# A change to a kernel

A Trainium2 kernel in raw Bass. Each change is traced through the code before it is run; then its result is given, and at the end why.

## The inputs

From the reference program:

~~~python
D_MODEL = 1024
BATCH = 1
SEQ = 256
DEPTH = 1
POOL_WINDOWS = (2, 4, 8, 16)
POOL_GROUPS = len(POOL_WINDOWS)
POOL_GROUP_W = 128
POOL_W = POOL_GROUPS * POOL_GROUP_W
GDN_HEADS = 8
GDN_DK = 128
GDN_DV = 128
GDN_W = GDN_HEADS * GDN_DK
GDN_CONV = 4
GDN_CHUNK = 64
N_BRANCH = 2
IN_SPLITS = (POOL_W,
             POOL_W + 3 * GDN_W,
             POOL_W + 4 * GDN_W,
             POOL_W + 4 * GDN_W + GDN_HEADS,
             POOL_W + 4 * GDN_W + 2 * GDN_HEADS)
IN_W = POOL_W + 4 * GDN_W + 2 * GDN_HEADS + N_BRANCH * D_MODEL
N_EXPERTS = 32
TOP_K = 4
EXPERT_HIDDEN = D_MODEL
SWIGLU_LIMIT = 7.0
SWIGLU_ALPHA = 1.702
MOE_BLOCK = 128
RMS_EPS = 1e-6
ADA_INIT_SCALE = 0.5
kernel_name = "hybrid_pool_gdn_moe_adaln"
_drawn_inputs = setup_inputs
def setup_inputs(seed: int = 0) -> dict:
    key = jax.random.key(seed)
    ks = jax.random.split(key, 26)
    L, D = DEPTH, D_MODEL
    nrm = lambda k, shape: jax.random.normal(k, shape, jnp.float32)
    fan = lambda k, shape, fan_in: nrm(k, shape) * fan_in ** -0.5
    dt = jnp.exp(jax.random.uniform(ks[11], (L, GDN_HEADS), jnp.float32,
                                    minval=math.log(1e-3), maxval=math.log(1e-1)))
    return {
        "x": nrm(ks[0], (BATCH, SEQ, D)),
        "c": nrm(ks[1], (BATCH, D)),
        "ada_w": fan(ks[2], (L, D, 6 * D), D) * ADA_INIT_SCALE,
        "ada_b": 0.01 * nrm(ks[3], (L, 6 * D)),
        "norm_mix_g": 1.0 + 0.05 * nrm(ks[4], (L, D)),
        "norm_ffn_g": 1.0 + 0.05 * nrm(ks[5], (L, D)),
        "w_in": fan(ks[6], (L, D, IN_W), D),
        "conv_w": fan(ks[7], (L, GDN_CONV, 3 * GDN_W), GDN_CONV),
        "pool_w": fan(ks[8], (L, POOL_GROUPS, POOL_GROUP_W, POOL_GROUP_W), POOL_GROUP_W),
        "pool_scale": 1.0 + 0.05 * nrm(ks[9], (L, POOL_W)),
        "a_log": jnp.log(jax.random.uniform(ks[10], (L, GDN_HEADS), jnp.float32, minval=1.0, maxval=16.0)),
        "dt_bias": dt + jnp.log(-jnp.expm1(-dt)),
        "gdn_norm_g": 1.0 + 0.05 * nrm(ks[12], (L, GDN_DV)),
        "w_pool_out": fan(ks[13], (L, POOL_W, D), POOL_W),
        "w_gdn_out": fan(ks[14], (L, GDN_W, D), GDN_W),
        "w_out": fan(ks[15], (L, D, D), D),
        "router_w": fan(ks[16], (L, D, N_EXPERTS), D),
        "router_b": 0.01 * nrm(ks[17], (L, N_EXPERTS)),
        "exp_w1": fan(ks[18], (L, N_EXPERTS, D, 2 * EXPERT_HIDDEN), D),
        "exp_b1": 0.01 * nrm(ks[19], (L, N_EXPERTS, 2 * EXPERT_HIDDEN)),
        "exp_w2": fan(ks[20], (L, N_EXPERTS, EXPERT_HIDDEN, D), EXPERT_HIDDEN),
        "exp_b2": 0.01 * nrm(ks[21], (L, N_EXPERTS, D)),
        "final_norm_g": 1.0 + 0.05 * nrm(ks[22], (D,)),
    }
def setup_inputs(seed=0):
    import zlib
    import numpy as np
    out = dict(_drawn_inputs(seed))
    spreads = {}
    factors = {'ada_b': 3.364,
     'norm_mix_g': 3.447,
     'pool_scale': 5.152,
     'a_log': 3.572,
     'gdn_norm_g': 7.455,
     'router_b': 49.232,
     'exp_b1': 64.0,
     'exp_b2': 64.0,
     'norm_ffn_g': 8.0}
    for name, (base, spread) in spreads.items():
        noise = np.random.default_rng([zlib.crc32(name.encode()), seed]).standard_normal(out[name].shape)
        drawn = base * np.exp(spread * noise) if base else spread * noise
        out[name] = __import__('jax').numpy.asarray(drawn.astype(out[name].dtype))
    for name, factor in factors.items():
        out[name] = (out[name] * factor).astype(out[name].dtype)
    return out
~~~

## The kernel

This version passes the check below. Parts that the changes do not touch are left out, as marked.

~~~python
from contextlib import ExitStack
import numpy as np
import concourse.bass as bass
from concourse import mybir
F32 = mybir.dt.float32
I32 = mybir.dt.int32
U32 = mybir.dt.uint32
ALU = mybir.AluOpType
ACT = mybir.ActivationFunctionType
AX = mybir.AxisListType
P = 128
D = 1024
S = 256
T = S // P
KC = D // P
HEADS = 8
HG = 4
HALF = P // 2
LEVELS = (2, 4, 8, 16, 32, 64)
WINDOWS = (2, 4, 8, 16)
POOL_W = 512
GDN_W = 1024
TAPS = 4
E = 32
TOPK = 4
SLOTS = 64
MAX_BLOCKS = E + TOPK * S // SLOTS
RING = 6
CW = 512
EPS = 1e-6
LIMIT = 7.0
ALPHA = 1.702
COL_POOL = 0
COL_QKV = POOL_W
COL_Z = COL_QKV + 3 * GDN_W
COL_BA = COL_Z + GDN_W
COL_GATE = COL_BA + 2 * HEADS
ROW_ADA_B = 0
ROW_C = 48
ROW_G1 = 56
ROW_G2 = 64
ROW_POOL = 72
ROW_GDN = 76
ROWS = 77
CONST = {}
# ... lines 46 to 52 left out
CONST_W = _at
# ... lines 54 to 57 left out
    def put(name, a):
        o, w = CONST[name]
        c[:, o:o + w] = a
# ... lines 61 to 81 left out
def program(nc, x, c, ada_w, ada_b, norm_mix_g, norm_ffn_g, w_in, conv_w, pool_w, pool_scale, a_log,
            dt_bias, gdn_norm_g, w_pool_out, w_gdn_out, w_out, router_w, router_b, exp_w1, exp_b1,
            exp_w2, exp_b2, final_norm_g, const, out):
    with ExitStack() as ctx:
        ctx.enter_context(nc.allow_non_contiguous_dma(reason="small parameter rows"))
        def sb(name, shape, dt=F32):
            return ctx.enter_context(nc.sbuf_tensor(name, shape, dt))
        def sem(name):
            return ctx.enter_context(nc.semaphore(name))
        ring = sb("ring", [P, RING, KC, CW])
        consts = sb("consts", [P, CONST_W])
        region_x = sb("region_x", [P, 2048])
        region_h = sb("region_h", [P, 2048])
        qkv = sb("qkv", [P, 24, S])
# ... lines 96 to 98 left out
        cols = sb("cols", [P, ROWS])
        conv_cols = sb("conv_cols", [P, TAPS, 24])
        mod = sb("mod", [P, 48])
        scale1 = sb("scale1", [P, KC])
        scale2 = sb("scale2", [P, KC])
        c_act = sb("c_act", [P, KC])
        rw = sb("rw", [P, KC, E])
        rb = sb("rb", [P, E])
        stat = sb("stat", [P, 2, 4])
# ... lines 108 to 110 left out
        small = sb("small", [P, 48])
        blocks_i = sb("blocks_i", [1, 2 * P + 1], I32)
        def const_tile(name):
            o, w = CONST[name]
            return consts[:, o:o + w]
        ident = const_tile("ident")
        ones = const_tile("ones")
        def over_heads(tile):
            return tile.unsqueeze(1).to_broadcast([P, HG, P])
        def per_head(a):
            return a.unsqueeze(2).to_broadcast([P, HG, P])
        xt = region_x[:, :].rearrange("p (t d) -> p t d", t=T)
        hT = region_h[:, :].rearrange("p (c s) -> p c s", c=KC)
# ... lines 124 to 132 left out
        wba = work[:, 8704:8832].rearrange("p (c n) -> p c n", c=KC)
        rows = work[:, 8832:8960]
        conv_rows = work[:, 8960:9088]
        ada_sum = region_z[:, :, :].rearrange("p (b a h) s -> p b a (h s)", b=2, a=2)
        def matrices(tensor, i):
            return tensor[:, i * 1024:(i + 1) * 1024].rearrange("p (t h n) -> p t h n", t=T, h=HG)
        decay = matrices(region_x, 0)
# ... lines 140 to 152 left out
        def take(n, parts=P):
            nonlocal m
            a = work[0:parts, m:m + n]
            m += n
            return a
# ... lines 158 to 191 left out
        bank = [ctx.enter_context(nc.psum_tensor(f"bank{i}", [P, 512], F32)) for i in range(8)]
        def pair(i):
            return bank[i][:, :].rearrange("p (a s) -> p a s", a=2)
        def quad(i):
            return bank[i][:, :].rearrange("p (h n) -> p h n", h=HG)
        const_in = sem("const_in")
        rows_in = sem("rows_in")
        x_in = sem("x_in")
        early_in = sem("early_in")
        b_in = sem("b_in")
        fin_in = sem("fin_in")
        out_done = sem("out_done")
        landed = [sem(f"landed{i}") for i in range(RING)]
        used = [sem(f"used{i}") for i in range(RING)]
        vec_chain = sem("vec_chain")
        pe_rows = sem("pe_rows")
        vec_cols = sem("vec_cols")
        act_c = sem("act_c")
        act_xsq = sem("act_xsq")
        act_xrms = sem("act_xrms")
        vec_xn = sem("vec_xn")
        pe_xT = sem("pe_xT")
        vec_adastep = sem("vec_adastep")
        vec_ada = sem("vec_ada")
        pe_ada = sem("pe_ada")
        vec_hT = sem("vec_hT")
# ... lines 218 to 322 left out
        vec_out = sem("vec_out")
        def cut(w, lo, n=CW):
            return w[0, :, lo:lo + n].rearrange("(c p) n -> p c n", p=P)
        def slot_as(i, c):
            return ring[:, i, :, :].rearrange("p c n -> p (c n)").rearrange("p (c n) -> p c n", c=c)
        chunks = [("ada", cut(ada_w, CW * i)) for i in range(4)]
        for i in range(6):
            chunks += [("qkv", cut(w_in, COL_QKV + CW * i)), ("ada2", cut(ada_w, CW * (4 + i)))]
        chunks += [("ada2", cut(ada_w, CW * 10)), ("pool", cut(w_in, COL_POOL)), ("ada2", cut(ada_w, CW * 11))]
# ... lines 332 to 334 left out
        chunks += [("gate1", cut(w_in, COL_GATE + D + CW * i)) for i in range(2)]
        chunks += [("gdn_out", cut(w_gdn_out, CW * i)) for i in range(2)]
        chunks += [("w_out", cut(w_out, CW * i)) for i in range(2)]
        chunk_no = {}
        for n, (kind, _) in enumerate(chunks):
            chunk_no.setdefault(kind, []).append(n)
        USES = len(chunks) // RING
# ... lines 342 to 344 left out
        def w_slot(n, j, k):
            return ring[:, n % RING, k, j * P:(j + 1) * P]
        block = ctx.enter_context(nc.Block())
        def further_blocks(eng, body):
            eng.wait_ge(vec_route, 1)
            count = eng.value_load(blocks_i[0:1, 2 * P:2 * P + 1], min_val=E, max_val=MAX_BLOCKS)
            with eng.Fori(1, count) as n:
                body(n)
            return count
        def at_least(eng, sem_, value):
            if not isinstance(value, int) or value > 0:
                eng.wait_ge(sem_, value)
        def expert_of(eng, n):
            return eng.value_load(blocks_i[0:1, bass.ds(n, 1)], min_val=0, max_val=E - 1)
        def start_of(eng, n):
            return eng.value_load(blocks_i[0:1, bass.ds(n + P, 1)], min_val=0, max_val=S - SLOTS)
        @block.sync
        def _(sp):
            sp.dma_start(rows[ROW_C:ROW_C + 8, :], c.rearrange("b (r n) -> (b r) n", n=P)).then_inc(rows_in, 16)
            sp.dma_start(rows[ROW_ADA_B:ROW_ADA_B + 48, :],
                         ada_b.rearrange("l (r n) -> (l r) n", n=P)).then_inc(rows_in, 16)
            sp.dma_start(consts[:, :], const).then_inc(const_in, 16)
            for t in range(T):
                sp.dma_start(xt[:, t, :], x[0, t * P:(t + 1) * P, :]).then_inc(x_in, 16)
            sp.wait_ge(rows_in, 16 * 10)
            for n, (kind, src) in enumerate(chunks):
                if n >= RING:
                    sp.wait_ge(used[n % RING], n // RING)
                dst = slot_as(n % RING, 4) if kind == "pool_out" else ring[:, n % RING, :, :]
                sp.dma_start(dst, src).then_inc(landed[n % RING], 16)
            def stream(n):
                e = 0 if isinstance(n, int) else expert_of(sp, n)
                for s in range(RING):
                    src = w1_dram[e, :, 2 * s:2 * s + 2, :] if s < 4 else w2_dram[e, s - 4]
                    sp.wait_ge(used[s], n + USES)
                    sp.dma_start(slot_as(s, 2), src).then_inc(landed[s], 16)
            stream(0)
            further_blocks(sp, stream)
            for t in range(T):
                sp.wait_ge(vec_out, t + 1)
                sp.dma_start(out[0, t * P:(t + 1) * P, :], fin[:, t, :]).then_inc(out_done, 16)
            sp.wait_ge(out_done, 16 * T)
        @block.gpsimd
        def _(pool):
            pool.dma_start(pw, pool_w[0].rearrange("g p n -> p g n")).then_inc(early_in, 16)
            pool.dma_start(wba, cut(w_in, COL_BA, 2 * HEADS)).then_inc(early_in, 16)
            pool.dma_start(small[:, 0:8], dt_bias[0].partition_broadcast(P)).then_inc(early_in, 16)
            pool.dma_start(small[:, 8:16], a_log[0].partition_broadcast(P)).then_inc(early_in, 16)
            pool.dma_start(rb[:, :], router_b[0].partition_broadcast(P)).then_inc(early_in, 16)
            pool.dma_start(rw[:, :, :], router_w[0].rearrange("(c p) n -> p c n", p=P)).then_inc(early_in, 16)
            for i in range(8):
                pool.wait_ge(act_silu, i + 1)
                src = qkv[:, 2 * i:2 * i + 2, :].rearrange("p a s -> p (a s)")
                nc.gpsimd.tensor_tensor(sq[:, i, :], src, src, ALU.mult).then_inc(pool_sq, 1)
            for g in range(2):
                for t in range(T):
                    b = 2 * g + t
                    pool.wait_ge(act_decay, b + 1)
                    nc.gpsimd.tensor_tensor(decay[:, t], decay[:, t], over_heads(const_tile("strict")), ALU.mult)
                    nc.gpsimd.tensor_tensor(decayT[:, t], decayT[:, t], over_heads(const_tile("causal")),
                                            ALU.mult).then_inc(pool_decay, 1)
                for t in range(T):
                    b = 2 * g + t
                    pool.wait_ge(vec_l, b + 1)
                    nc.gpsimd.tensor_tensor(inv[:, t], decay[:, t], over_heads(const_tile("off1")),
                                            ALU.mult).then_inc(pool_off, 1)
                    pool.wait_ge(vec_lT, b + 1)
                    nc.gpsimd.tensor_tensor(invT[:, t], lT[:, t], over_heads(const_tile("off1T")),
                                            ALU.mult).then_inc(pool_off, 1)
                for i, s in enumerate(LEVELS):
                    for t in range(T):
                        if i:
                            pool.wait_ge(pe_prod, 12 * g + 2 * (i - 1) + t + 1)
                        nc.gpsimd.tensor_tensor(off[:, t], lT[:, t], over_heads(const_tile(f"off{s}T")),
                                                ALU.mult).then_inc(pool_off, 1)
            pool.wait_ge(vec_w, 2)
            for b in range(4):
                pool.wait_ge(vec_o, b + 1)
                nc.gpsimd.tensor_tensor(o_sq[:, b, :], o_flat[:, b, :], o_flat[:, b, :], ALU.mult).then_inc(pool_osq, 1)
            for i in range(2):
                at = slice(i * SLOTS, i * SLOTS + E)
                pool.dma_start(b1_rows[at, :], exp_b1[0][:, i * D:(i + 1) * D]).then_inc(b_in, 16)
                pool.dma_start(b2_rows[at, :], exp_b2[0][:, i * 512:(i + 1) * 512]).then_inc(b_in, 16)
            pool.dma_start(fin_g, final_norm_g.partition_broadcast(P)).then_inc(fin_in, 16)
        @block.scalar
        def _(act):
            for j in range(TAPS):
                act.dma_start(conv_rows[24 * j:24 * j + 24, :],
                              conv_w[0, j, :].rearrange("(r n) -> r n", n=P)).then_inc(rows_in, 16)
            for row, src, n in ((ROW_G1, norm_mix_g, 8), (ROW_G2, norm_ffn_g, 8), (ROW_POOL, pool_scale, 4),
                                (ROW_GDN, gdn_norm_g, 1)):
                act.dma_start(rows[row:row + n, :], src.rearrange("l (r n) -> (l r) n", n=P)).then_inc(rows_in, 16)
            act.wait_ge(vec_cols, 1)
            nc.scalar.activation(c_act[:, :], cols[:, ROW_C:ROW_C + 8], ACT.Silu).then_inc(act_c, 1)
            act.wait_ge(x_in, 16 * T)
            for t in range(T):
                nc.scalar.activation(region_y[:, 4 * t:4 * t + 4, :].rearrange("p c s -> p (c s)"), xt[:, t, :],
                                     ACT.Square, accum_out=stat[:, 0, t:t + 1]).then_inc(act_xsq, 1)
            act.wait_ge(act_xsq, 2)
            act.wait_ge(vec_cols, 2)
            nc.scalar.activation(stat[:, 0, 2:4], stat[:, 0, 0:2], ACT.Sqrt, scale=1.0 / D,
                                 bias=small[:, 16:17]).then_inc(act_xrms, 1)
            for i in range(12):
                act.wait_ge(vec_conv, i + 1)
                a = qkv[:, 2 * i:2 * i + 2, :]
                nc.scalar.activation(a, a, ACT.Silu).then_inc(act_silu, 1)
            act.wait_ge(pe_ba, 1)
            act.wait_ge(vec_ba, 1)
            nc.scalar.activation(heads_in[:, BETA], bank[4][:, 0:32].rearrange("p (t n) -> p t n", t=T)[:, :, 0:8],
                                 ACT.Sigmoid).then_inc(act_ba, 1)
            for i in range(4):
                if i == 2:
                    act.wait_ge(vec_ba, 2)
                    nc.scalar.activation(heads_in[:, EMAG], heads_in[:, MAG], ACT.Exp, scale=-1.0)
                    nc.scalar.activation(small[:, 24:32], small[:, 8:16], ACT.Exp).then_inc(act_ba, 1)
                act.wait_ge(pe_pair, 14 + i + 1)
                nc.scalar.activation(region_y[:, 2 * i:2 * i + 2, :], pair((14 + i) % 4),
                                     ACT.Sigmoid).then_inc(act_pair, 1)
            act.wait_ge(pe_ssq, 1)
            nc.scalar.activation(norms, bank[4][0:2 * HEADS, 0:S], ACT.Sqrt, scale=const_tile("qscale")[0:2 * HEADS, :],
                                 bias=small[0:2 * HEADS, 17:18]).then_inc(act_norm, 1)
            act.wait_ge(vec_g, 2)
            nc.scalar.activation(heads_in[:, EG:KDF + 1], heads_in[:, EG:KDF + 1], ACT.Exp).then_inc(act_ba, 1)
            def z_copy(i):
                act.wait_ge(pe_z, i + 1)
                nc.scalar.activation(region_z[:, 2 * i:2 * i + 2, :], pair(7), ACT.Silu).then_inc(act_z, 1)
            def gate1_copy(i):
                act.wait_ge(pe_gate1, i + 1)
                nc.scalar.activation(gate1[:, 2 * i:2 * i + 2, :], pair(6 + i % 2), ACT.Sigmoid).then_inc(act_gate1, 1)
            for g in range(2):
                for t in range(T):
# ... lines 476 to 481 left out
                for i in range(len(LEVELS)):
                    for t in range(T):
                        act.wait_ge(pe_prod, 12 * g + 2 * i + t + 1)
                        nc.scalar.activation(prod[:, t], quad(3 * t + 1), ACT.Copy).then_inc(act_prod, 1)
                for t in range(T):
                    act.wait_ge(pe_uw, 2 * g + t + 1)
                    nc.scalar.activation(vb[:, t], quad(3 * t), ACT.Copy).then_inc(act_u, 1)
                if g:
                    gate1_copy(0)
# ... lines 491 to 522 left out
            def gathered(m):
                act.wait_ge(pe_gather, m + 1)
                at_least(act, pe_xturn, m)
                nc.scalar.activation(x_nat, bank[3][:, :], ACT.Copy).then_inc(act_xnat, 1)
            def turned_x(m):
                act.wait_ge(pe_xturn, m + 1)
                nc.scalar.activation(xT.rearrange("p c a s -> p (c a s)"), bank[3][:, :], ACT.Copy).then_inc(act_xT, 1)
            def turned_act(n, b):
                act.wait_ge(pe_actT, 2 * n + b + 1)
                nc.scalar.activation(actT[:, b].rearrange("p c a s -> p (c a s)"), bank[b][:, 0:256],
                                     ACT.Copy).then_inc(act_actT, 1)
            def serve(n):
                for b in range(2):
                    act.wait_ge(vec_glu, 2 * n + b + 1)
                    at_least(act, vec_act, 2 * n + b - 1)
                    nc.scalar.activation(sig[:, b, :], glu[:, b, :], ACT.Sigmoid, scale=ALPHA).then_inc(act_sig, 1)
                gathered(n + 1)
                act.wait_ge(pe_selT, n + 1)
                nc.scalar.activation(wselT, bank[2][:, 0:T * P], ACT.Copy).then_inc(act_selT, 1)
                turned_act(n, 0)
                turned_x(n + 1)
                turned_act(n, 1)
# ... lines 545 to 548 left out
            for i in range(4):
                act.wait_ge(vec_fin, i + 1)
                nc.scalar.activation(fin_sq[:, i // 2, (i % 2) * 512:(i % 2 + 1) * 512],
                                     fin[:, i // 2, (i % 2) * 512:(i % 2 + 1) * 512], ACT.Square,
                                     accum_out=stat[:, 0, i:i + 1]).then_inc(act_fin, 1)
            for t in range(T):
                act.wait_ge(vec_rms, 2 * t + 1)
                nc.scalar.activation(stat[:, 1, t:t + 1], stat[:, 1, t:t + 1], ACT.Sqrt, scale=1.0 / D,
                                     bias=small[:, 16:17]).then_inc(act_rms, 1)
        @block.tensor
        def _(pe):
            def arrived(n):
                pe.wait_ge(landed[n % RING], 16 * (n // RING + 1))
            done_chunk = []
            def free_slot(n):
                done_chunk.append(n)
            def carry(mm):
                if done_chunk:
                    mm.then_inc(used[done_chunk.pop() % RING], 1)
            def project(out_ap, n, j, rhs, kc=KC, w=None):
                for k in range(kc):
                    mm = nc.tensor.matmul(out_ap, w(k) if w else w_slot(n, j, k), rhs[:, k, :],
                                          start=(k == 0), stop=(k == kc - 1))
                    if k == 0:
                        carry(mm)
                return mm
            pe.wait_ge(const_in, 16)
            pe.wait_ge(rows_in, 16 * 10)
            nc.tensor.transpose(bank[6][:, 0:ROWS], rows[0:ROWS, :], ident[0:ROWS, 0:ROWS])
            nc.tensor.transpose(bank[6][:, 128:128 + 96], conv_rows[0:96, :], ident[0:96, 0:96]).then_inc(pe_rows, 1)
            pe.wait_ge(vec_xn, 2)
            for f in range(KC):
                for t in range(T):
                    mm = nc.tensor.transpose(pair(f // 2)[:, f % 2, t * P:(t + 1) * P],
                                             xt[:, t, f * P:(f + 1) * P], ident)
            mm.then_inc(pe_xT, 1)
            def ada_columns(n, out_ap):
                pe.wait_ge(vec_ada, n + 1)
                slot = (chunk_no["ada"] + chunk_no["ada2"])[n] % RING
                for j in range(4):
                    mm = nc.tensor.matmul(out_ap[:, j:j + 1], ada_sum[:, n % 2, 0, j * P:(j + 1) * P],
                                          ones[:, 0:1], start=True, stop=True)
                    if j == 0:
                        mm.then_inc(used[slot], 1)
                mm.then_inc(pe_ada, 1)
            for n in range(4):
                ada_columns(n, bank[5][:, 4 * n:4 * n + 4])
            pe.wait_ge(vec_hT, 1)
            released = {}
            for i in range(12):
                released[i] = (vec_conv, i + 1)
# ... lines 600 to 603 left out
            def pair_of(i, n, j, rhs, kc=KC, w=None):
                if i >= 4:
                    pe.wait_ge(*released[i - 4])
                for a in range(2):
                    mm = project(pair(i % 4)[:, a, :], n, j + a, rhs, kc, w and (lambda k, a=a: w(k, a)))
                mm.then_inc(pe_pair, 1)
                return mm
            def ada2_columns(m):
                ada_columns(4 + m, bank[7][:, 4 * m:4 * m + 4])
            for i in range(12):
                n = chunk_no["qkv"][i // 2]
                arrived(n)
# ... lines 616 to 663 left out
            def pool_out_pair(i):
                pair_of(18 + i, n, 0, y_pool, 4, lambda k, a: wp[:, k, (2 * i + a) * P:(2 * i + a + 1) * P])
# ... lines 666 to 679 left out
            def z_pair(i):
                n = chunk_no["z"][i // 2]
                arrived(n)
                pe.wait_ge(*((act_z, i) if i else (vec_mod2, 1)))
                for a in range(2):
                    mm = project(pair(7)[:, a, :], n, 2 * (i % 2) + a, hT)
                mm.then_inc(pe_z, 1)
                if i % 2:
                    free_slot(n)
            def gate1_pair(i):
                n = chunk_no["gate1"][i // 2]
                arrived(n)
                if i == 1:
                    pe.wait_ge(act_z, 4)
                if i > 1:
                    pe.wait_ge(act_gate1, i - 1)
                for a in range(2):
                    mm = project(pair(6 + i % 2)[:, a, :], n, 2 * (i % 2) + a, hT)
                mm.then_inc(pe_gate1, 1)
                if i % 2:
                    free_slot(n)
# ... lines 701 to 794 left out
            def tail_pair(i, n, b, rhs):
                for a in range(2):
                    mm = project(pair(b)[:, a, :], n, 2 * (i % 2) + a, rhs)
                mm.then_inc(pe_tail, 1)
                if i % 2:
                    free_slot(n)
# ... lines 801 to 860 left out
                mm = nc.tensor.matmul(bank[5][:, t * E:(t + 1) * E], const_tile("before"), mask[:, t, :],
                                      start=True, stop=(t == 0))
# ... lines 863 to 868 left out
            def gather(m):
                pe.wait_ge(vec_sel, m + 1)
                at_least(pe, act_xT, m)
                for t in range(T):
                    for h in range(2):
                        mm = nc.tensor.matmul(bank[3][h * SLOTS:(h + 1) * SLOTS, :], sel[:, t, :],
                                              h2[:, t, h * 512:(h + 1) * 512], start=(t == 0), stop=(t == T - 1))
                mm.then_inc(pe_gather, 1)
            def turn_x(m):
                pe.wait_ge(act_xnat, m + 1)
                for c in range(4):
                    mm = nc.tensor.transpose(bank[3][:, c * P:(c + 1) * P], x_nat[:, c * P:(c + 1) * P], ident)
                mm.then_inc(pe_xturn, 1)
            def turn_act(n, b):
                pe.wait_ge(vec_act, 2 * n + b + 1)
                for c in range(2):
                    mm = nc.tensor.transpose(bank[b][:, c * P:(c + 1) * P], act_nat[:, b, c * P:(c + 1) * P], ident)
                mm.then_inc(pe_actT, 1)
            def bias(n):
                pe.wait_ge(act_xT, n + 1)
                pe.wait_ge(vec_onehot, n + 1)
                for h in range(2):
                    for b in range(2):
                        nc.tensor.matmul(bank[b][h * SLOTS:(h + 1) * SLOTS, :], onehot[b * SLOTS:b * SLOTS + E, :],
                                         b1_rows[b * SLOTS:b * SLOTS + E, h * 512:(h + 1) * 512],
                                         start=True, stop=False)
            def hidden(n, q, i, b):
                c = 2 * q + i
                for h in range(2):
                    lo = b * D + h * 512
                    mm = nc.tensor.matmul(bank[b][h * SLOTS:(h + 1) * SLOTS, :], xT[:, c % 4, c // 4, :],
                                          slot_as(q, 2)[:, i, lo:lo + 512], start=False, stop=(c == KC - 1))
                return mm
# ... lines 902 to 915 left out
            def w2_chunk(n, b):
                pe.wait_ge(act_actT, 2 * n + b + 1)
                pe.wait_ge(landed[4 + b], 16 * (n + USES + 1))
                for h in range(2):
                    for c in range(2):
                        for o in range(2):
                            lo = c * D + o * 512
                            mm = nc.tensor.matmul(bank[2][o * SLOTS:(o + 1) * SLOTS, :], actT[:, b, c, h, :],
                                                  slot_as(4 + b, 2)[:, h, lo:lo + 512],
                                                  start=(b + h + c == 0), stop=(b + h + c == 3))
                mm.then_inc(used[4 + b], 1)
            def combine(n, last=False):
                pe.wait_ge(vec_y, n + 1)
                pe.wait_ge(act_selT, n + 1)
                for t in range(T):
                    for h in range(2):
                        at = slice(h * SLOTS, (h + 1) * SLOTS)
                        mm = nc.tensor.matmul(bank[4 + 2 * t + h][:, :], wselT[at, t * P:(t + 1) * P], y_nat[at, :],
                                              start=False, stop=last, skip_group_check=True)
                    if last:
                        mm.then_inc(pe_moe, 1)
            def biases_out():
                pe.wait_ge(vec_route, 1)
                pe.wait_ge(vec_b2, 2)
                for t in range(T):
                    for h in range(2):
                        at = slice(h * SLOTS, h * SLOTS + E)
                        nc.tensor.matmul(bank[4 + 2 * t + h][:, :], gatewT[at, t * P:(t + 1) * P], b2_rows[at, :],
                                         start=True, stop=False, skip_group_check=True)
            def turn_sel(n):
                pe.wait_ge(vec_wsel, n + 1)
                for t in range(T):
                    mm = nc.tensor.transpose(bank[2][:, t * P:(t + 1) * P],
                                             wsel[:, t].rearrange("p a s -> p (a s)"), ident)
                mm.then_inc(pe_selT, 1)
            def finish_block(n):
                turn_sel(n)
                turn_act(n, 0)
                turn_x(n + 1)
                turn_act(n, 1)
                pe.wait_ge(act_selT, n + 1)
                w2_chunk(n, 0)
                w2_chunk(n, 1)
            def serve(n):
                bias(n)
                for q in range(4):
                    w1_chunk(n, q)
                gather(n + 1)
                combine(n - 1)
                finish_block(n)
# ... lines 966 to 968 left out
            nc.tensor.matmul(bank[6][:, 32:32 + E], blocks_row, const_tile("causal")[0:E, 0:E],
                             start=True, stop=True).then_inc(pe_ends, 1)
            turn_x(0)
            pe.wait_ge(b_in, 16 * 4)
# ... lines 973 to 991 left out
        def _(dve):
            chain = [0]
            def link(*steps):
                for ins in steps:
                    chain[0] += 1
                    ins.then_inc(vec_chain, 1)
                dve.wait_ge(vec_chain, chain[0])
            tt, ts, stt = nc.vector.tensor_tensor, nc.vector.tensor_scalar, nc.vector.scalar_tensor_tensor
            copy, recip = nc.vector.tensor_copy, nc.vector.reciprocal
            link(nc.vector.memset(small[:, 16:17], EPS))
            dve.wait_ge(const_in, 16)
            ts(small[:, 17:18], const_tile("qscale"), EPS, None, ALU.mult)
            dve.wait_ge(pe_rows, 1)
            copy(cols[:, :], bank[6][:, 0:ROWS]).then_inc(vec_cols, 1)
            copy(conv_cols[:, :, :], bank[6][:, 128:128 + 96].rearrange("p (j b) -> p j b", j=TAPS)).then_inc(vec_cols, 1)
            dve.wait_ge(vec_cols, 2)
            dve.wait_ge(act_xrms, 1)
            link(recip(stat[:, 0, 2:4], stat[:, 0, 2:4]))
            for t in range(T):
                ts(xt[:, t, :], xt[:, t, :], stat[:, 0, 2 + t:3 + t], None, ALU.mult).then_inc(vec_xn, 1)
            def ada_sums(n, place):
                dve.wait_ge(landed[place % RING], 16 * (place // RING + 1))
                if n > 1:
                    dve.wait_ge(pe_ada, n - 1)
                w = ring[:, place % RING, :, :]
                for k in range(KC):
                    half = ada_sum[:, n % 2, k % 2, :]
                    if k > 1:
                        dve.wait_ge(vec_adastep, KC * n + k - 1)
                        ins = stt(half, w[:, k, :], c_act[:, k:k + 1], half, ALU.mult, ALU.add)
                    else:
                        ins = ts(half, w[:, k, :], c_act[:, k:k + 1], None, ALU.mult)
                    ins.then_inc(vec_adastep, 1)
                dve.wait_ge(vec_adastep, KC * n + KC)
                tt(ada_sum[:, n % 2, 0, :], ada_sum[:, n % 2, 0, :], ada_sum[:, n % 2, 1, :], ALU.add)\
                    .then_inc(vec_ada, 1)
            dve.wait_ge(act_c, 1)
            for n in range(4):
                ada_sums(n, chunk_no["ada"][n])
            dve.wait_ge(pe_ada, 4)
            link(tt(mod[:, 0:16], bank[5][:, 0:16], cols[:, 0:16], ALU.add))
            link(stt(scale1[:, :], mod[:, 8:16], 1.0, cols[:, ROW_G1:ROW_G1 + 8], ALU.add, ALU.mult))
            dve.wait_ge(pe_xT, 1)
            for f in range(KC):
                ins = ts(hT[:, f, :], pair(f // 2)[:, f % 2, :], scale1[:, f:f + 1], mod[:, f:f + 1], ALU.mult, ALU.add)
            ins.then_inc(vec_hT, 1)
            for i in range(12):
                dve.wait_ge(pe_pair, i + 1)
                src = pair(i % 4)
# ... lines 1041 to 1053 left out
                    else:
                        steps[1].then_inc(vec_conv, 1)
                if i % 2:
                    ada_sums(4 + i // 2, chunk_no["ada2"][i // 2])
            for m in (6, 7):
                ada_sums(4 + m, chunk_no["ada2"][m])
            dve.wait_ge(pe_ba, 1)
            dve.wait_ge(early_in, 16 * 6)
            tt(heads_in[:, APLUS], bank[4][:, 0:32].rearrange("p (t n) -> p t n", t=T)[:, :, 8:16],
               small[:, 0:8].unsqueeze(1).to_broadcast([P, T, HEADS]), ALU.add).then_inc(vec_ba, 1)
            dve.wait_ge(vec_ba, 1)
            stt(heads_in[:, MAG], heads_in[:, APLUS], -1.0, heads_in[:, APLUS], ALU.mult, ALU.max).then_inc(vec_ba, 1)
            for i in range(2):
                dve.wait_ge(pe_pair, 12 + i + 1)
                copy(u_pool[:, 2 * i:2 * i + 2, :], pair(i)).then_inc(vec_pair, 1)
            dve.wait_ge(vec_pair, 2)
            src, held = u_pool, (pool_a, pool_b)
# ... lines 1071 to 1073 left out
                     copy(dst[:, i:4, 0:w], src[:, i:4, 0:w]))
                src = dst
            counts = const_tile("count").rearrange("p (g n) -> p g n", g=4)
            dve.wait_ge(const_in, 16)
            for i, w in enumerate(WINDOWS):
                src = held[i % 2]
                link(tt(pool_b[:, i, 0:16], src[:, i, 0:16], counts[:, i, :], ALU.mult),
# ... lines 1081 to 1099 left out
                ins = ts(y_pool[:, i, :], pair(4 + i // 2)[:, i % 2, :], cols[:, ROW_POOL + i:ROW_POOL + i + 1], None,
                         ALU.mult)
            ins.then_inc(vec_ypool, 1)
            dve.wait_ge(pe_ada, 12)
            link(tt(mod[:, 16:48], bank[7][:, 0:32], cols[:, 16:48], ALU.add))
            stt(scale2[:, :], mod[:, 32:40], 1.0, cols[:, ROW_G2:ROW_G2 + 8], ALU.add, ALU.mult).then_inc(vec_mod2, 1)
            dve.wait_ge(act_norm, 1)
            recip(norms, norms).then_inc(vec_rnorm, 1)
            for i in range(8):
                dve.wait_ge(pe_norm, i + 1)
                a = qkv[:, 2 * i:2 * i + 2, :]
                tt(a, a, pair(4 + i % 2), ALU.mult).then_inc(vec_norm, 1)
            for i in range(4):
                dve.wait_ge(pe_pair, 18 + i + 1)
                a = region_y[:, 2 * i:2 * i + 2, :]
                dve.wait_ge(act_pair, i + 1)
                tt(a, a, pair((18 + i) % 4), ALU.mult).then_inc(vec_pair, 1)
            dve.wait_ge(act_ba, 3)
            link(tt(heads_in[:, BEG], heads_in[:, BETA], heads_in[:, EG], ALU.mult))
            def squares(b):
                dve.wait_ge(pool_osq, b + 1)
                nc.vector.tensor_reduce(small[:, 32 + HG * b:32 + HG * (b + 1)],
                                        o_sq[:, b, :].rearrange("p (h n) -> p h n", h=HG),
                                        AX.X, ALU.add).then_inc(vec_ossq, 1)
            def norm_output(b):
                dve.wait_ge(act_orms, b + 1)
                rms = small[:, 32 + HG * b:32 + HG * (b + 1)]
                link(recip(rms, rms))
                a = o_flat[:, b, :].rearrange("p (h n) -> p h n", h=HG)
                tt(a, a, per_head(rms), ALU.mult).then_inc(vec_on, 1)
# ... lines 1130 to 1132 left out
                def head(what, t, h):
                    return heads_in[:, what, t, HG * g + h:HG * g + h + 1]
                lo, hi = slice(0, HALF), slice(HALF, P)
                def heads(what, t):
                    return per_head(heads_in[:, what, t, HG * g:HG * g + HG])
# ... lines 1138 to 1258 left out
            def select(e, start):
                for t in range(T):
                    ins = ts(sel[:, t, :], slots[:, bass.ds(start, SLOTS)],
                             slot_of[:, t, bass.ds(e, 1)], None, ALU.is_equal)
                ins.then_inc(vec_sel, 1)
            def mark(e):
                ts(onehot, ones[:, 0:SLOTS], const_tile("expert")[:, bass.ds(e, 1)], None, ALU.mult)\
                    .then_inc(vec_onehot, 1)
# ... lines 1267 to 1310 left out
            def gated(n, b):
                at_least(dve, vec_act, 2 * n + b - 1)
                src = bank[b][:, :].rearrange("p (i a) -> p a i", a=2)
                ts(glu[:, b, :], src[:, 0, :], LIMIT, None, ALU.min).then_inc(vec_glu, 1)
                ts(lin[:, b, :], src[:, 1, :], LIMIT, -LIMIT, ALU.min, ALU.max).then_inc(vec_lin, 1)
                dve.wait_ge(vec_lin, 4 * n + 2 * b + 1)
                stt(lin[:, b, :], lin[:, b, :], 1.0, glu[:, b, :], ALU.add, ALU.mult).then_inc(vec_lin, 1)
                dve.wait_ge(vec_lin, 4 * n + 2 * b + 2)
                dve.wait_ge(act_sig, 2 * n + b + 1)
                at_least(dve, pe_actT, 2 * n + b - 1)
                tt(act_nat[:, b, :].rearrange("q (c p) -> q p c", c=2), lin[:, b, :].rearrange("q (p c) -> q p c", c=2),
                   sig[:, b, :].rearrange("q (p c) -> q p c", c=2), ALU.mult).then_inc(vec_act, 1)
# ... lines 1323 to 1361 left out
_INS = ["x", "c", "ada_w", "ada_b", "norm_mix_g", "norm_ffn_g", "w_in", "conv_w", "pool_w", "pool_scale", "a_log",
        "dt_bias", "gdn_norm_g", "w_pool_out", "w_gdn_out", "w_out", "router_w", "router_b", "exp_w1", "exp_b1",
        "exp_w2", "exp_b2", "final_norm_g"]
_OUT = (1, S, D)
def kernel(**inputs):
# ... lines 1367 to 1372 left out
    for name in _INS:
        a = _np.ascontiguousarray(inputs[name])
        arrays[f"in_{name}_dram"] = a
        args.append(nc.dram_tensor(f"in_{name}_dram", a.shape, _mybir.dt.from_np(a.dtype), kind="ExternalInput").ap())
    arrays["in_const_dram"] = constants()
    args.append(nc.dram_tensor("in_const_dram", (P, CONST_W), _mybir.dt.float32, kind="ExternalInput").ap())
    args.append(nc.dram_tensor("out_0_dram", _OUT, _mybir.dt.float32, kind="ExternalOutput").ap())
# ... lines 1380 to 1383 left out
~~~

## The check

Each version is built for the chip and then run in the instruction-level simulator with its race detector on. The run must end, and the outputs must be finite and agree with the reference within bounds. A version can fail by a data race, a semaphore race, a deadlock, NaN or inf, wrong values, a read of memory that it has not written, or a refusal by the build. The simulator fills memory that was never written with NaN and refuses most reads of bytes that still belong to an earlier tile.

## Change 1, to the kernel above

~~~diff
--- before.py
+++ after.py
@@ -35,8 +35,8 @@
 COL_Z = COL_QKV + 3 * GDN_W
 COL_BA = COL_Z + GDN_W
 COL_GATE = COL_BA + 2 * HEADS
-ROW_ADA_B = 0
-ROW_C = 48
+ROW_C = 0
+ROW_ADA_B = 8
 ROW_G1 = 56
 ROW_G2 = 64
 ROW_POOL = 72
@@ -133,6 +133,7 @@
         wba = work[:, 8704:8832].rearrange("p (c n) -> p c n", c=KC)
         rows = work[:, 8832:8960]
         conv_rows = work[:, 8960:9088]
+        ada_row = qkv[:, 22:24, :].rearrange("p a s -> p (a s)")
         ada_sum = region_z[:, :, :].rearrange("p (b a h) s -> p b a (h s)", b=2, a=2)
         def matrices(tensor, i):
             return tensor[:, i * 1024:(i + 1) * 1024].rearrange("p (t h n) -> p t h n", t=T, h=HG)
@@ -192,10 +193,14 @@
         bank = [ctx.enter_context(nc.psum_tensor(f"bank{i}", [P, 512], F32)) for i in range(8)]
         def pair(i):
             return bank[i][:, :].rearrange("p (a s) -> p a s", a=2)
+        def turned(f):
+            return pair((1, 2, 3, 7)[f // 2])[:, f % 2, :]
         def quad(i):
             return bank[i][:, :].rearrange("p (h n) -> p h n", h=HG)
         const_in = sem("const_in")
         rows_in = sem("rows_in")
+        c_in = sem("c_in")
+        tables_in = sem("tables_in")
         x_in = sem("x_in")
         early_in = sem("early_in")
         b_in = sem("b_in")
@@ -204,8 +209,12 @@
         landed = [sem(f"landed{i}") for i in range(RING)]
         used = [sem(f"used{i}") for i in range(RING)]
         vec_chain = sem("vec_chain")
+        pe_c = sem("pe_c")
+        act_adarow = sem("act_adarow")
+        pe_adacol = sem("pe_adacol")
         pe_rows = sem("pe_rows")
         vec_cols = sem("vec_cols")
+        vec_eps = sem("vec_eps")
         act_c = sem("act_c")
         act_xsq = sem("act_xsq")
         act_xrms = sem("act_xrms")
@@ -325,7 +334,8 @@
             return w[0, :, lo:lo + n].rearrange("(c p) n -> p c n", p=P)
         def slot_as(i, c):
             return ring[:, i, :, :].rearrange("p c n -> p (c n)").rearrange("p (c n) -> p c n", c=c)
-        chunks = [("ada", cut(ada_w, CW * i)) for i in range(4)]
+        chunks = [("ada", ada_w[0, 2 * P * q:2 * P * (q + 1), 0:2 * D].rearrange("(c p) n -> p c n", p=P))
+                  for q in range(4)]
         for i in range(6):
             chunks += [("qkv", cut(w_in, COL_QKV + CW * i)), ("ada2", cut(ada_w, CW * (4 + i)))]
         chunks += [("ada2", cut(ada_w, CW * 10)), ("pool", cut(w_in, COL_POOL)), ("ada2", cut(ada_w, CW * 11))]
@@ -335,6 +345,7 @@
         chunks += [("gate1", cut(w_in, COL_GATE + D + CW * i)) for i in range(2)]
         chunks += [("gdn_out", cut(w_gdn_out, CW * i)) for i in range(2)]
         chunks += [("w_out", cut(w_out, CW * i)) for i in range(2)]
+        parts_of = {"ada": 2, "pool_out": 4}
         chunk_no = {}
         for n, (kind, _) in enumerate(chunks):
             chunk_no.setdefault(kind, []).append(n)
@@ -360,18 +371,19 @@
             return eng.value_load(blocks_i[0:1, bass.ds(n + P, 1)], min_val=0, max_val=S - SLOTS)
         @block.sync
         def _(sp):
-            sp.dma_start(rows[ROW_C:ROW_C + 8, :], c.rearrange("b (r n) -> (b r) n", n=P)).then_inc(rows_in, 16)
-            sp.dma_start(rows[ROW_ADA_B:ROW_ADA_B + 48, :],
-                         ada_b.rearrange("l (r n) -> (l r) n", n=P)).then_inc(rows_in, 16)
-            sp.dma_start(consts[:, :], const).then_inc(const_in, 16)
+            sp.dma_start(rows[ROW_C:ROW_C + 8, :], c.rearrange("b (r n) -> (b r) n", n=P)).then_inc(c_in, 16)
+            sp.dma_start(consts[:, 0:2 * P], const[:, 0:2 * P]).then_inc(const_in, 16)
             for t in range(T):
                 sp.dma_start(xt[:, t, :], x[0, t * P:(t + 1) * P, :]).then_inc(x_in, 16)
-            sp.wait_ge(rows_in, 16 * 10)
             for n, (kind, src) in enumerate(chunks):
                 if n >= RING:
                     sp.wait_ge(used[n % RING], n // RING)
-                dst = slot_as(n % RING, 4) if kind == "pool_out" else ring[:, n % RING, :, :]
+                dst = ring[:, n % RING, :, :]
+                if kind in parts_of:
+                    dst = slot_as(n % RING, parts_of[kind])
                 sp.dma_start(dst, src).then_inc(landed[n % RING], 16)
+                if n == RING - 1:
+                    sp.dma_start(consts[:, 2 * P:CONST_W], const[:, 2 * P:CONST_W]).then_inc(tables_in, 16)
             def stream(n):
                 e = 0 if isinstance(n, int) else expert_of(sp, n)
                 for s in range(RING):
@@ -428,22 +440,26 @@
             pool.dma_start(fin_g, final_norm_g.partition_broadcast(P)).then_inc(fin_in, 16)
         @block.scalar
         def _(act):
+            act.dma_start(rows[ROW_ADA_B:ROW_ADA_B + 48, :],
+                          ada_b.rearrange("l (r n) -> (l r) n", n=P)).then_inc(rows_in, 16)
             for j in range(TAPS):
                 act.dma_start(conv_rows[24 * j:24 * j + 24, :],
                               conv_w[0, j, :].rearrange("(r n) -> r n", n=P)).then_inc(rows_in, 16)
             for row, src, n in ((ROW_G1, norm_mix_g, 8), (ROW_G2, norm_ffn_g, 8), (ROW_POOL, pool_scale, 4),
                                 (ROW_GDN, gdn_norm_g, 1)):
                 act.dma_start(rows[row:row + n, :], src.rearrange("l (r n) -> (l r) n", n=P)).then_inc(rows_in, 16)
-            act.wait_ge(vec_cols, 1)
-            nc.scalar.activation(c_act[:, :], cols[:, ROW_C:ROW_C + 8], ACT.Silu).then_inc(act_c, 1)
+            act.wait_ge(pe_c, 1)
+            nc.scalar.activation(c_act[:, :], bank[7][:, 0:8], ACT.Silu).then_inc(act_c, 1)
             act.wait_ge(x_in, 16 * T)
             for t in range(T):
                 nc.scalar.activation(region_y[:, 4 * t:4 * t + 4, :].rearrange("p c s -> p (c s)"), xt[:, t, :],
                                      ACT.Square, accum_out=stat[:, 0, t:t + 1]).then_inc(act_xsq, 1)
             act.wait_ge(act_xsq, 2)
-            act.wait_ge(vec_cols, 2)
+            act.wait_ge(vec_eps, 1)
             nc.scalar.activation(stat[:, 0, 2:4], stat[:, 0, 0:2], ACT.Sqrt, scale=1.0 / D,
                                  bias=small[:, 16:17]).then_inc(act_xrms, 1)
+            act.wait_ge(used[3], 1)
+            nc.scalar.activation(ada_row, bank[5][:, :], ACT.Copy).then_inc(act_adarow, 1)
             for i in range(12):
                 act.wait_ge(vec_conv, i + 1)
                 a = qkv[:, 2 * i:2 * i + 2, :]
@@ -565,35 +581,55 @@
             def carry(mm):
                 if done_chunk:
                     mm.then_inc(used[done_chunk.pop() % RING], 1)
-            def project(out_ap, n, j, rhs, kc=KC, w=None):
+            def project(out_ap, n, j, rhs, kc=KC, w=None, each=None):
                 for k in range(kc):
+                    if each:
+                        pe.wait_ge(each, k + 1)
                     mm = nc.tensor.matmul(out_ap, w(k) if w else w_slot(n, j, k), rhs[:, k, :],
                                           start=(k == 0), stop=(k == kc - 1))
                     if k == 0:
                         carry(mm)
                 return mm
+            def ada_rows(q):
+                arrived(q)
+                w = slot_as(q % RING, 2)
+                for i in range(2):
+                    for j in range(4):
+                        mm = nc.tensor.matmul(bank[5][32 * j:32 * j + 32, :],
+                                              c_act[:, 2 * q + i:2 * q + i + 1].to_broadcast([P, 32]),
+                                              w[:, i, CW * j:CW * (j + 1)],
+                                              start=(q + i == 0), stop=(q == 3 and i == 1))
+                mm.then_inc(used[q % RING], 1)
             pe.wait_ge(const_in, 16)
-            pe.wait_ge(rows_in, 16 * 10)
+            pe.wait_ge(c_in, 16)
+            nc.tensor.transpose(bank[7][:, 0:8], rows[ROW_C:ROW_C + 8, :], ident[0:8, 0:8]).then_inc(pe_c, 1)
+            pe.wait_ge(act_c, 1)
+            ada_rows(0)
+            pe.wait_ge(vec_xn, 2)
+            for f in range(KC):
+                for t in range(T):
+                    mm = nc.tensor.transpose(turned(f)[:, t * P:(t + 1) * P], xt[:, t, f * P:(f + 1) * P], ident)
+            mm.then_inc(pe_xT, 1)
+            ada_rows(1)
+            ada_rows(2)
+            pe.wait_ge(rows_in, 16 * 9)
             nc.tensor.transpose(bank[6][:, 0:ROWS], rows[0:ROWS, :], ident[0:ROWS, 0:ROWS])
             nc.tensor.transpose(bank[6][:, 128:128 + 96], conv_rows[0:96, :], ident[0:96, 0:96]).then_inc(pe_rows, 1)
-            pe.wait_ge(vec_xn, 2)
-            for f in range(KC):
-                for t in range(T):
-                    mm = nc.tensor.transpose(pair(f // 2)[:, f % 2, t * P:(t + 1) * P],
-                                             xt[:, t, f * P:(f + 1) * P], ident)
-            mm.then_inc(pe_xT, 1)
+            ada_rows(3)
+            pe.wait_ge(act_adarow, 1)
+            for i in range(4):
+                mm = nc.tensor.matmul(bank[4][:, 4 * i:4 * i + 4], ada_row[:, i * P:(i + 1) * P],
+                                      ident.rearrange("p (j a) -> p a j", j=4)[:, 0, :], start=True, stop=True)
+            mm.then_inc(pe_adacol, 1)
             def ada_columns(n, out_ap):
                 pe.wait_ge(vec_ada, n + 1)
-                slot = (chunk_no["ada"] + chunk_no["ada2"])[n] % RING
+                slot = chunk_no["ada2"][n] % RING
                 for j in range(4):
                     mm = nc.tensor.matmul(out_ap[:, j:j + 1], ada_sum[:, n % 2, 0, j * P:(j + 1) * P],
                                           ones[:, 0:1], start=True, stop=True)
                     if j == 0:
                         mm.then_inc(used[slot], 1)
                 mm.then_inc(pe_ada, 1)
-            for n in range(4):
-                ada_columns(n, bank[5][:, 4 * n:4 * n + 4])
-            pe.wait_ge(vec_hT, 1)
             released = {}
             for i in range(12):
                 released[i] = (vec_conv, i + 1)
@@ -604,12 +640,15 @@
             def pair_of(i, n, j, rhs, kc=KC, w=None):
                 if i >= 4:
                     pe.wait_ge(*released[i - 4])
+                elif i:
+                    pe.wait_ge(vec_hT, KC)
                 for a in range(2):
-                    mm = project(pair(i % 4)[:, a, :], n, j + a, rhs, kc, w and (lambda k, a=a: w(k, a)))
+                    mm = project(pair(i % 4)[:, a, :], n, j + a, rhs, kc, w and (lambda k, a=a: w(k, a)),
+                                 vec_hT if i + a == 0 else None)
                 mm.then_inc(pe_pair, 1)
                 return mm
             def ada2_columns(m):
-                ada_columns(4 + m, bank[7][:, 4 * m:4 * m + 4])
+                ada_columns(m, bank[7][:, 4 * m:4 * m + 4])
             for i in range(12):
                 n = chunk_no["qkv"][i // 2]
                 arrived(n)
@@ -998,17 +1037,15 @@
                 dve.wait_ge(vec_chain, chain[0])
             tt, ts, stt = nc.vector.tensor_tensor, nc.vector.tensor_scalar, nc.vector.scalar_tensor_tensor
             copy, recip = nc.vector.tensor_copy, nc.vector.reciprocal
-            link(nc.vector.memset(small[:, 16:17], EPS))
-            dve.wait_ge(const_in, 16)
-            ts(small[:, 17:18], const_tile("qscale"), EPS, None, ALU.mult)
+            nc.vector.memset(small[:, 16:17], EPS).then_inc(vec_eps, 1)
+            dve.wait_ge(act_xrms, 1)
+            link(recip(stat[:, 0, 2:4], stat[:, 0, 2:4]))
+            for t in range(T):
+                ts(xt[:, t, :], xt[:, t, :], stat[:, 0, 2 + t:3 + t], None, ALU.mult).then_inc(vec_xn, 1)
             dve.wait_ge(pe_rows, 1)
             copy(cols[:, :], bank[6][:, 0:ROWS]).then_inc(vec_cols, 1)
             copy(conv_cols[:, :, :], bank[6][:, 128:128 + 96].rearrange("p (j b) -> p j b", j=TAPS)).then_inc(vec_cols, 1)
             dve.wait_ge(vec_cols, 2)
-            dve.wait_ge(act_xrms, 1)
-            link(recip(stat[:, 0, 2:4], stat[:, 0, 2:4]))
-            for t in range(T):
-                ts(xt[:, t, :], xt[:, t, :], stat[:, 0, 2 + t:3 + t], None, ALU.mult).then_inc(vec_xn, 1)
             def ada_sums(n, place):
                 dve.wait_ge(landed[place % RING], 16 * (place // RING + 1))
                 if n > 1:
@@ -1025,16 +1062,15 @@
                 dve.wait_ge(vec_adastep, KC * n + KC)
                 tt(ada_sum[:, n % 2, 0, :], ada_sum[:, n % 2, 0, :], ada_sum[:, n % 2, 1, :], ALU.add)\
                     .then_inc(vec_ada, 1)
-            dve.wait_ge(act_c, 1)
-            for n in range(4):
-                ada_sums(n, chunk_no["ada"][n])
-            dve.wait_ge(pe_ada, 4)
-            link(tt(mod[:, 0:16], bank[5][:, 0:16], cols[:, 0:16], ALU.add))
+            dve.wait_ge(pe_adacol, 1)
+            link(tt(mod[:, 0:16].rearrange("p (j i) -> p i j", j=4),
+                    bank[4][:, 0:16].rearrange("p (i j) -> p i j", i=4),
+                    cols[:, ROW_ADA_B:ROW_ADA_B + 16].rearrange("p (j i) -> p i j", j=4), ALU.add))
             link(stt(scale1[:, :], mod[:, 8:16], 1.0, cols[:, ROW_G1:ROW_G1 + 8], ALU.add, ALU.mult))
             dve.wait_ge(pe_xT, 1)
             for f in range(KC):
-                ins = ts(hT[:, f, :], pair(f // 2)[:, f % 2, :], scale1[:, f:f + 1], mod[:, f:f + 1], ALU.mult, ALU.add)
-            ins.then_inc(vec_hT, 1)
+                ins = ts(hT[:, f, :], turned(f), scale1[:, f:f + 1], mod[:, f:f + 1], ALU.mult, ALU.add)
+                ins.then_inc(vec_hT, 1)
             for i in range(12):
                 dve.wait_ge(pe_pair, i + 1)
                 src = pair(i % 4)
@@ -1054,9 +1090,9 @@
                     else:
                         steps[1].then_inc(vec_conv, 1)
                 if i % 2:
-                    ada_sums(4 + i // 2, chunk_no["ada2"][i // 2])
+                    ada_sums(i // 2, chunk_no["ada2"][i // 2])
             for m in (6, 7):
-                ada_sums(4 + m, chunk_no["ada2"][m])
+                ada_sums(m, chunk_no["ada2"][m])
             dve.wait_ge(pe_ba, 1)
             dve.wait_ge(early_in, 16 * 6)
             tt(heads_in[:, APLUS], bank[4][:, 0:32].rearrange("p (t n) -> p t n", t=T)[:, :, 8:16],
@@ -1074,7 +1110,8 @@
                      copy(dst[:, i:4, 0:w], src[:, i:4, 0:w]))
                 src = dst
             counts = const_tile("count").rearrange("p (g n) -> p g n", g=4)
-            dve.wait_ge(const_in, 16)
+            dve.wait_ge(tables_in, 16)
+            ts(small[:, 17:18], const_tile("qscale"), EPS, None, ALU.mult)
             for i, w in enumerate(WINDOWS):
                 src = held[i % 2]
                 link(tt(pool_b[:, i, 0:16], src[:, i, 0:16], counts[:, i, :], ALU.mult),
@@ -1100,8 +1137,8 @@
                 ins = ts(y_pool[:, i, :], pair(4 + i // 2)[:, i % 2, :], cols[:, ROW_POOL + i:ROW_POOL + i + 1], None,
                          ALU.mult)
             ins.then_inc(vec_ypool, 1)
-            dve.wait_ge(pe_ada, 12)
-            link(tt(mod[:, 16:48], bank[7][:, 0:32], cols[:, 16:48], ALU.add))
+            dve.wait_ge(pe_ada, 8)
+            link(tt(mod[:, 16:48], bank[7][:, 0:32], cols[:, ROW_ADA_B + 16:ROW_ADA_B + 48], ALU.add))
             stt(scale2[:, :], mod[:, 32:40], 1.0, cols[:, ROW_G2:ROW_G2 + 8], ALU.add, ALU.mult).then_inc(vec_mod2, 1)
             dve.wait_ge(act_norm, 1)
             recip(norms, norms).then_inc(vec_rnorm, 1)
~~~

### Trace

1. The diff in order.
   - ROW_C becomes 0 and ROW_ADA_B becomes 8.
   - `ada_row` is a view of qkv[:, 22:24]. `turned(f)` uses banks 1, 2, 3, 7.
   - New semaphores: c_in, tables_in, pe_c, act_adarow, pe_adacol, vec_eps.
   - The four "ada" chunks become 256 rows by 2048 columns, and `parts_of` picks the slot view.
   - sync: c goes to c_in, consts is loaded in two parts, the rows_in wait goes.
   - scalar: loads ada_b, makes c_act from bank 7, waits vec_eps, copies bank 5 to ada_row.
   - tensor: `ada_rows`, a new prologue, per-k waits in `project`, `ada_columns` renumbered.
   - vector: prologue reordered, mod from bank 4, vec_hT counted to 8, ada_sums renumbered, `small[:, 17:18]` written later, pe_ada 8.

2. Row map. c fills rows 0..7, ada_b 8..55, G1 56..63, G2 64..71, pool 72..75, gdn 76: no overlap and no gap in 0..76. rows_in now counts one ada_b, four conv and four others, nine DMAs, and tensor waits `16 * 9`. c has c_in, waited earlier on the same queue, so the 77-row transpose reads only landed rows. The later bias read is `cols[:, ROW_ADA_B + 16:ROW_ADA_B + 48]`, which is 24..55, as needed.

3. Is the c transpose legal, and is c_act right? `rows[ROW_C:ROW_C + 8, :]` starts at partition 0, as `ident[0:8, 0:8]` does. Its output bank[7][p, k] is c[128k + p]. Scalar waits pe_c before reading, and tensor waits act_c before using c_act. That wait also precedes the turned(6) and turned(7) writes into bank 7.

4. Chunk shape. A slot holds 8 * 512 = 4096 values per partition; `slot_as(q, 2)` gives [P, 2, 2048]. With q=0, i=0 the rows are 0..127 against c_act column 0. With q=1, i=1 they are 384..511 against column 3. With q=3, i=1 they are 896..1023 against column 7. Every contraction pairs the right rows.

5. Does accumulation in bank 5 survive the flags? The start flag is set for q=0, i=0 at each j, and each j writes partitions 32j..32j+31, its own quadrant. The Trainium skill's PSUM page says first_mm clears bits per bank and quadrant, so j=1 does not clear j=0. All K are 128, so these are column tiles of one row tile, which that page allows in one bank. Transposes between ada_rows(0) and ada_rows(1) touch banks 1, 2, 3, 7; the later two touch bank 6. Bank 5 keeps its bits until q=3.

6. Broadcast stationary `to_broadcast([P, 32])` has step 0 in the free dimension and one value per partition; partitions step by one row. No printed rule refuses it. All 32 output rows of a quadrant are equal and all are written, so the full ACT read of bank 5 meets no unwritten bytes.

7. ada_row. Scalar waits `used[3]` at 1. The first increment of used[3] is on the last matmul of ada_rows(3), and later ones come from tensor afterwards, so 1 cannot be met early. The TensorE page states that matmuls complete in program order, which covers q=0..2. The destination qkv[:, 22:24] has no printed earlier writer. Its read by tensor ends at pe_adacol, which vector awaits before any conv work.

8. Column order. The moving operand is ident[p, 32j], one at p = 32j. So bank4[m, 4i+j] = ada[512j + 128i + m], block 4j + i. The add writes mod at "(j i) -> i j", position 4j + i, from bank "(i j)", with bias cols 8 + 4j + i. For i=3, j=3 that is mod column 15 and bias 23. Values agree.

9. Prologue cycle check. tensor: c_in, act_c, ada_rows(0), vec_xn 2, transposes, ada_rows(1), (2), rows, (3), act_adarow. scalar: pe_c, x_in, vec_eps, act_xrms, used[3]. vector: memset, act_xrms, xn, pe_rows, pe_adacol. sync's first six chunks need no release. No cycle appears. xn is written only after act_xrms, which follows both Square reads of xt.

10. Does hT race bank reuse? pair_of(0) writes bank 0, which turned never uses; at a=0 it waits vec_hT 1..8 before k=0..7, and a=1 follows. pair_of(1) waits 8 before bank 1, pair 2 and 3 likewise by queue order. Bank 7 is next written by ada2_columns(0), behind vec_ada 1, which vector issues after all hT reads. Bank 4's mod read precedes hT as well, so the later ba matmuls are behind it.

11. Renumbered sums. n runs 0..7: n=0 waits adastep 1..6 at k=2..7, then 8; n=7 waits 57..62, then 64. For n=2, pe_ada 1 frees the half. The total of pe_ada is 8, and vector waits 8. Slot release takes chunk_no["ada2"][n] % 6: n=0 is chunk 5, slot 5. Slots 0..3 get one release from ada_rows, matching the sync waits for chunks 6..9.

12. Split constants. const_in now covers columns 0..255, and ident is read on it alone. Whether ident and ones are those columns lies in the constant layout, left out. The rest is awaited only by vector, at `tables_in`. Pool's first printed use of a table, "strict", follows act_decay; scalar has by then passed `vec_g` 2. The vector increments of vec_g are left out, though the gap after the counts is a place for them.

13. Is scalar's norms read ordered? It takes `qscale` and `small[0:2 * HEADS, 17:18]` after only `pe_ssq`, while vector writes column 17 after pooling begins and gives it no increment of its own. The old order came through vec_cols. pe_pair 18 does not help: by the release pattern it would be behind the pool copies only, which precede this write. The tie must come through tensor: the squared sums use bank 4, which the pool group outputs `pair(4 + i // 2)` also use. If the sums come after the pool groups, tensor has already waited for pooled data that vector makes after the write. If they come before, nothing printed orders it. Those tensor lines are left out, so this stays open.

14. The removed vec_cols waits on scalar covered EPS, now vec_eps, and c_act, now pe_c. Vector's removed const_in wait served qscale, now after tables_in. The removed act_c wait on vector is replaced through pe_adacol, which follows act_c on tensor, so ada_sums may read c_act.

15. Weighing. Every printed new access closes except step 13, where a data race would be met if the squared sums precede the pool groups. That is the riskiest access; bank 4 shared with the pool outputs, which vector reads before its own wait for the norms, makes the safe order the more natural one. A pass is forecast, with a data race as the main alternative.

Verdict before the run: it passes the check (chance of passing: 66 in 100).

### Result

The version passed the check. It also gave the right result on a Trainium2 chip.

## Why change 1 passed

A near version failed with a data race:

~~~text
PsumBankConflict: PSUM bank conflict (core 0): PE WRITE(bank0) and the earlier DVE READ(bank0) both use PSUM bank 0, partitions 0-31, and nothing orders them: the earlier instruction is DVE instruction #10 and engine PE is only synchronized with DVE instructions through #9.
[cut]
~~~

From that version to this one:

~~~diff
--- before.py
+++ after.py
@@ -194,4 +194,6 @@
         def pair(i):
             return bank[i][:, :].rearrange("p (a s) -> p a s", a=2)
+        def turned(f):
+            return pair((1, 2, 3, 7)[f // 2])[:, f % 2, :]
         def quad(i):
             return bank[i][:, :].rearrange("p (h n) -> p h n", h=HG)
@@ -607,6 +609,5 @@
             for f in range(KC):
                 for t in range(T):
-                    mm = nc.tensor.transpose(pair(f // 2)[:, f % 2, t * P:(t + 1) * P],
-                                             xt[:, t, f * P:(f + 1) * P], ident)
+                    mm = nc.tensor.transpose(turned(f)[:, t * P:(t + 1) * P], xt[:, t, f * P:(f + 1) * P], ident)
             mm.then_inc(pe_xT, 1)
             ada_rows(1)
@@ -1069,5 +1070,5 @@
             dve.wait_ge(pe_xT, 1)
             for f in range(KC):
-                ins = ts(hT[:, f, :], pair(f // 2)[:, f % 2, :], scale1[:, f:f + 1], mod[:, f:f + 1], ALU.mult, ALU.add)
+                ins = ts(hT[:, f, :], turned(f), scale1[:, f:f + 1], mod[:, f:f + 1], ALU.mult, ALU.add)
                 ins.then_inc(vec_hT, 1)
             for i in range(12):
~~~

The riskiest new ordering is the early start of the first projection. The old single `pe.wait_ge(vec_hT, 1)` stood behind all eight `hT` writes. Now `pair_of(0)` waits `pe.wait_ge(each, k + 1)`, so its first matmul needs only one `vec_hT` increment and writes bank 0 while vector is still producing `hT`.

The near version kept the transposes in `pair(f // 2)`, so f=0 and f=1 both sat in bank 0. Counting vector's printed instructions (memset, reciprocal, two `xt` scalings, two copies, the `mod` add, `scale1`), f=0 is #9 and f=1 is #10. This fits the message exactly: PE had waited through #9 and wrote bank 0 while #10 still read it.

`turned` moves the transposes to `(1, 2, 3, 7)`, so no `hT` step reads bank 0. Banks 1 to 3 are rewritten by `pair_of` only after `pe.wait_ge(vec_hT, KC)`. Bank 7's earlier reader, the Silu, is passed by `pe.wait_ge(act_c, 1)`. Its next printed writer, `ada2_columns`, waits `vec_ada`, which vector issues after the `hT` loop.

The rule, from the message and the Trainium skill's PSUM page: two engines' accesses to one bank and quadrant must be ordered, reads included, even at different columns.

The trace in hindsight. Step 10 decided it: bank 0, "which turned never uses", is exactly what the near version lacked. The eight-count wait before bank 1 is not among the lines that differ, so the near version already had it; that wait keeps the moved banks safe but is not the repair. 

The final weighing put the main risk elsewhere, in step 13: the order of the `small[:, 17:18]` write and scalar's `norms` read. It leaned on left-out tensor lines and on what seemed "more natural". The pass shows that the checker met no race there; the printed lines still do not show which wait orders the two. Step 12 likewise rested on the left-out constant layout and the left-out `vec_g` increments; the check found no early read of the tables. Step 6 left the step-0 stationary operand without a supporting rule; the build and the chip run accepted it.

To carry over. When one wait for a whole loop is split into a count per step, check that the bank the consumer writes after the first count is not still being read by the producer's later steps.
